# A change to a kernel

A Trainium2 kernel in raw Bass. Each change is traced through the code before it is run; then its result is given, and at the end why.

## The inputs

From the reference program:

~~~python
D_MODEL = 1024
BATCH = 1
SEQ = 256
DEPTH = 2
GRID_W = 64
CTX_LEN = 256
HEAD_DIM = 64
BLOCK = 128
WINDOW = 128
ROPE_BASE = 10000.0
NORM_EPS = 1e-6
NEG_INF = -1e30
N_BRANCH = 4
BRANCH_WIDTH = 256
RW_HEADS = 4
RW_WIDTH = RW_HEADS * HEAD_DIM
RW_DECAY_LORA = 64
RW_AAA_LORA = 64
RW_MV_LORA = 32
RW_GATE_LORA = 128
RW_GN_EPS = 64e-5
SW_HEADS = 4
SW_KV_HEADS = 2
MLA_HEADS = 4
MLA_NOPE = 64
MLA_ROPE = 32
MLA_V = 64
MLA_Q_RANK = 256
MLA_KV_RANK = 128
GA_HEADS = 4
GA_KV_HEADS = 2
D_FF = 3584
N_EXPERTS = 8
TOP_K = 2
D_FF_EXPERT = 3584
MOE_BLOCK = 128
IN_WIDTHS = (4 * RW_WIDTH,
             SW_HEADS * HEAD_DIM, SW_KV_HEADS * HEAD_DIM, SW_KV_HEADS * HEAD_DIM,
             MLA_Q_RANK, MLA_KV_RANK, MLA_ROPE,
             GA_HEADS * HEAD_DIM, GA_KV_HEADS * HEAD_DIM, GA_KV_HEADS * HEAD_DIM,
             N_BRANCH * D_MODEL)
kernel_name = 'hybrid_flow_backbone'
~~~

The reference program's inputs, by name, type and shape:

~~~text
x: float32 [1, 256, 1024]
c: float32 [1, 1024]
ctx: float32 [1, 256, 1024]
c_ctx: float32 [1024]
w_mod: float32 [2, 1024, 6144]
b_mod: float32 [2, 6144]
norm1: float32 [2, 1024]
norm2: float32 [2, 1024]
w_in: float32 [2, 1024, 6560]
w_branch: float32 [2, 4, 256, 1024]
w_out: float32 [2, 1024, 1024]
rw_mu: float32 [2, 2, 1024]
rw_w0: float32 [2, 2, 256]
rw_w1: float32 [2, 2, 256, 64]
rw_w2: float32 [2, 2, 64, 256]
rw_a0: float32 [2, 2, 256]
rw_a1: float32 [2, 2, 256, 64]
rw_a2: float32 [2, 2, 64, 256]
rw_v0: float32 [1, 256]
rw_v1: float32 [1, 256, 32]
rw_v2: float32 [1, 32, 256]
rw_g1: float32 [2, 256, 128]
rw_g2: float32 [2, 128, 256]
rw_k_k: float32 [2, 256]
rw_k_a: float32 [2, 256]
rw_r_k: float32 [2, 256]
rw_ln_w: float32 [2, 256]
rw_ln_b: float32 [2, 256]
sw_sink: float32 [2, 4]
mla_q_norm: float32 [2, 256]
mla_w_uq: float32 [2, 256, 384]
mla_kv_norm: float32 [2, 128]
mla_w_ukv: float32 [2, 128, 512]
ga_q_norm: float32 [2, 64]
ga_k_norm: float32 [2, 64]
ffn_w1: float32 [1, 1024, 3584]
ffn_w3: float32 [1, 1024, 3584]
ffn_w2: float32 [1, 3584, 1024]
moe_router: float32 [1, 1024, 8]
moe_w1: float32 [1, 8, 1024, 3584]
moe_w3: float32 [1, 8, 1024, 3584]
moe_w2: float32 [1, 8, 3584, 1024]
final_norm: float32 [1024]
~~~

## The kernel

This version passes the check below. Parts that the changes do not touch are left out, as marked.

~~~python
import numpy as np
import concourse.bass as bass
from concourse import mybir
from contextlib import ExitStack
P = 128
D = 1024
KD = D // P
CTX = 256
LAT = 256
TOK = CTX + LAT
DEPTH = 2
UW = 2048
# ... lines 13 to 50 left out
for _name, _w in (("ones", 128), ("sel", 2), ("ident", 128), ("heads", 128), ("rot64", 128), ("rot96", 128), ("tri", 128),
                  ("cos64", 256), ("sin64", 256), ("cos96", 256), ("sin96", 256), ("band", 512),
# ... lines 53 to 125 left out
def backbone(nc, wstream, small, vecs, consts, router, xin, out, known):
# ... lines 127 to 129 left out
    with ctx:
# ... lines 131 to 164 left out
        bank = [ctx.enter_context(nc.psum_tensor(f"bank{i}", [P, TOK], F32)) for i in range(8)]
# ... lines 166 to 170 left out
        products = sem("products")
# ... lines 172 to 183 left out
        def C(name, n=128, at=0):
            return cn[:, CN[name] + at:CN[name] + at + n]
        def S(name, at=0, n=128):
# ... lines 187 to 300 left out
        ptg = part("slot_rows", [P, LAT], tile_at(24))
# ... lines 302 to 312 left out
        def _(sp):
# ... lines 314 to 330 left out
                sp.dma_start(moe_slot(s)[0], wstream[DENSE_UNITS + s]).then_inc(moe_loaded[s], 16)
            with sp.Fori(1, EXPERTS * MOE_UNITS // MOE_RING) as i:
                for s in range(MOE_RING):
                    sp.wait_ge(moe_used, MOE_RING * i + (MOE_UNITS + s - MOE_RING + 1))
                    sp.dma_start(moe_slot(s)[0], wstream[MOE_RING * i + (DENSE_UNITS + s)]).then_inc(moe_loaded[s], 16)
            sp.wait_ge(*done("over"))
            again = sp.value_load(over_i[0:1, 0:1], min_val=0, max_val=3)
            def load(first, j, q):
                s = q % MOE_RING
                sp.wait_ge(moe_used, j * MOE_UNITS + ((EXPERTS + 1) * MOE_UNITS + q - MOE_RING + 1))
                sp.dma_start(moe_slot(s)[0], wstream[first + q]).then_inc(moe_loaded[s], 16)
            def first_unit(j):
                e = sp.value_load(over_i[0:1, bass.ds(j + 1, 1)], min_val=0, max_val=EXPERTS - 1)
                return sp.snap(e * MOE_UNITS + DENSE_UNITS)
            first = first_unit(0)
            for q in range(AHEAD):
                load(first, 0, q)
            with sp.If(again > 0):
                with sp.Fori(0, again) as j:
                    first = first_unit(j)
                    for q in range(AHEAD, MOE_UNITS):
                        load(first, j, q)
                    first = first_unit(j + 1)
                    for q in range(AHEAD):
                        load(first, j + 1, q)
            for k in (0, KD // 2):
                sp.wait_ge(*done("final", k + KD // 2 - 1))
                sp.dma_start(out[:, k:k + KD // 2, :], hT[:, k:k + KD // 2, CTX:TOK]).then_inc(out_stored, 16)
            sp.wait_ge(out_stored, 32)
        @block.tensor
        def _(pe):
            def mm(o, lhsT, rhs, first=True, last=True):
                return nc.tensor.matmul(o, lhsT, rhs, start=first, stop=last)
            def three(o, left, right, first, last):
                mm(o, left[0], right[0], first, False)
                mm(o, left[0], right[1], False, False)
                return mm(o, left[1], right[0], False, last)
            half = [0]
            def next_half():
                j = half[0]
                half[0] += 1
                u, cols = half_at(j)
                pe.wait_ge(*done("weights low", j))
                return j, wh[:, j % 4, :], ring_low[:, u % RING, cols]
            def half_done(ins, j, *step):
                u, _ = half_at(j)
                ins.then_inc(*tick(unit_used if j % 2 else products, *step))
                book.same(step, ("used", j))
            def project(o, w, stage, l, cols, width=P):
                high, low = h_parts[stage]
                for k in range(KD):
                    pe.wait_ge(*done("h low", stage, l, k))
                    left = (w[0][:, k * P:k * P + width], w[1][:, k * P:k * P + width])
                    ins = three(o, left, (high[:, k, cols], low[:, k, cols]), k == 0, k == KD - 1)
                return ins
            def mod_row(l, m, b):
                u = MOD_AT[l, m]
                pe.wait_ge(unit_loaded[u % RING], 16 * (u // RING + 1))
                w = ring[:, u % RING, :]
                for k in range(KD):
                    g = k % 4
                    ins = mm(bank[b][32 * g:32 * g + 32, 0:UC], csil[:, k, :], w[:, k * UC:(k + 1) * UC],
                             k < 4, k >= 4)
                ins.then_inc(*tick(unit_used, "mod row product", l, m))
            def mod_turn(l, m, half, b):
                pe.wait_ge(*done("mod row", l, m))
                for c in range(2):
                    at = (half * 2 + c) * P
                    ins = mm(bank[b][:, UC + 2 * c:UC + 2 * c + 2], T(ROWS)[:, at:at + P], C("sel", 2))
                ins.then_inc(*tick(products, "mod product", l, m))
            def first_modulation():
                pe.wait_ge(*done("csil rest"))
                for n in range(EARLY_MODS + 1):
                    if n < EARLY_MODS:
                        if n >= 2:
                            pe.wait_ge(*done("mod row", 0, EARLY_ORDER[n - 2]))
                        mod_row(0, EARLY_ORDER[n], n % 2)
                    if n >= 1:
                        if n >= 3:
                            pe.wait_ge(*done("mod", 0, EARLY_ORDER[n - 3]))
# ... lines 411 to 416 stand in the diff
                    ins = mm(bank[b][:, cols], C("ones"), T(NSQ[tag[0]] + k)[:, cols], k == 0, k == KD - 1)
                if KD - 1 in some:
                    ins.then_inc(*tick(products, "mean square", tag))
            def mean_square_of_sum(tag, cols, b):
                pe.wait_ge(*done("square added", tag, KD - 2))
                mm(bank[b][:, cols], C("ones"), T(NSQ[tag[0]])[:, cols], True, False)
                pe.wait_ge(*done("square", tag, KD - 1))
                mm(bank[b][:, cols], C("ones"), T(NSQ[tag[0]] + KD - 1)[:, cols], False, True)\
                    .then_inc(*tick(products, "mean square", tag))
            def project_two(o, stage, l, *steps):
                halves = [next_half() for _ in range(2)]
                high, low = h_parts[stage]
                for k in range(KD):
                    pe.wait_ge(*done("h low", stage, l, k))
                    at = slice(k * P, (k + 1) * P)
                    for b, (j, *w) in enumerate(halves):
                        ins = three(o[b][:], (w[0][:, at], w[1][:, at]), (high[:, k, :], low[:, k, :]), k == 0, k == KD - 1)
                        if k == KD - 1:
                            half_done(ins, j, *steps[b])
            def rwkv_in(l):
                if l:
                    project_two(bank[0:2], "rwkv", l, *(("f product", l, t) for t in IN_ORDER[0:2]))
                for i, t in enumerate(IN_ORDER):
                    if i >= 2 * l:
                        j, *w = next_half()
                        if i >= 4:
                            pe.wait_ge(*done("f0", l, IN_ORDER[i - 4]))
                        half_done(project(bank[i % 4][:], w, "rwkv", l, slice(0, TOK)), j, "f product", l, t)
                    if i == 2:
                        inner(l)
                    if i == 3:
                        direction(l, 0)
                    if i == 4:
                        kk_sums(l)
                    if i == 5:
                        kk_spread(l)
                        gates_up(l)
                first_gram(l)
                second_decays(l)
            def inner(l):
                pe.wait_ge(small_loaded, 16 * (l + 1))
                pe.wait_ge(const_loaded, 32)
                for k in range(2):
                    pe.wait_ge(*done("shift", l, 6 + k))
                for n, name in enumerate(("w1", "a1", "g1") + (("v1",) if l else ())):
                    wid = 32 if name == "v1" else P
                    for k in range(2):
                        ins = mm(bank[4 + n][0:wid, :], S(name, k * wid, wid), T(Z_ + k), k == 0, k == 1)
                    ins.then_inc(*tick(products, "inner product", l, name))
            def direction(l, d):
                half_rows = slice(0, HD)
                for j in range(2):
                    pe.wait_ge(*done("inner", l, "a1" if j else "w1"))
                    mm(bank[4 + j][:], S("w2", j * P)[half_rows, :], T(TH_)[half_rows, :])\
                        .then_inc(*tick(products, "decay product", l, d, j))
                for j in range(2):
                    pe.wait_ge(*done("inner", l, "v1" if j and l else "g1"))
                    mm(bank[6 + j][:], S("a2", j * P)[half_rows, :], T(AH_)[half_rows, :])\
                        .then_inc(*tick(products, "rate product", l, d, j))
            def second_decays(l):
                half_rows = slice(HD, 2 * HD)
                for j in range(2):
                    pe.wait_ge(*done("f0", l, IN_ORDER[4 + j]))
                    mm(bank[j][:], S("w2", j * P)[half_rows, :], T(TH_)[half_rows, :])\
                        .then_inc(*tick(products, "decay product", l, 1, j))
            def second_rates(l):
                half_rows = slice(HD, 2 * HD)
                for j in range(2):
                    pe.wait_ge(*done("g", l, j))
                    mm(bank[6 + j][:], S("a2", j * P)[half_rows, :], T(AH_)[half_rows, :])\
                        .then_inc(*tick(products, "rate product", l, 1, j))
            def kk_sums(l):
                for j in range(2):
                    pe.wait_ge(*done("decay", l, 0, j))
                    pe.wait_ge(*done("kk square", l, j))
                for j in range(2):
                    for c in range(NCH):
                        ins = mm(bank[4][32 * c:32 * c + 32, j * CH:(j + 1) * CH], C("heads", 32, HD - 16),
                                 T(KDIR_ + j)[:, c * CH:(c + 1) * CH])
                ins.then_inc(*tick(products, "kk sum", l))
# ... lines 497 to 512 left out
            def turn_v(l):
                pe.wait_ge(*done("v", l, 1))
                for c in range(NCH):
                    if c % 2 == 0:
                        pe.wait_ge(*done("rate read", l, 1, c // 2))
                    for j in range(2):
                        ins = nc.tensor.transpose(bank[6 + c // 2][:, (c % 2 * 2 + j) * P:(c % 2 * 2 + j + 1) * P],
                                                  T(V_ + j)[:, c * CH:(c + 1) * CH], C("ident"))
# ... lines 521 to 648 left out
            def solve(l, n):
# ... lines 650 to 653 left out
                if n:
                    last_power(l, n - 1)
                    carry_u0(l, n - 1)
                    pe.wait_ge(*done("C", l, n))
# ... lines 658 to 683 left out
                pe.wait_ge(*(done("W", l, n - 1) if n else done("C", l, 0)))
# ... lines 685 to 703 left out
                for i in range(4):
                    ins = nc.tensor.transpose(bank[2][:, i * P:(i + 1) * P],
                                              (bh(d, i) if i < 2 else kh(d, i - 2))[:, cols], C("ident"))
# ... lines 707 to 732 left out
            def attention_in(l):
                outs, own_cols, lat = attention_products(l), slice(lo(l), TOK), slice(CTX, TOK)
                def product(n):
                    j, *w = next_half()
                    _, _, cols = outs[n]
# ... lines 738 to 740 left out
                def head_sum(j):
                    pe.wait_ge(*done("group end", l, 7))
                    mm(bank[4 + j][:, own_cols], C("heads"), T(Y_ + j)[:, own_cols]).then_inc(*tick(products, "y sum", l, j))
                def head_var(j):
                    pe.wait_ge(*done("y square", l, j))
                    mm(bank[6 + j][:, own_cols], C("heads"), T(TMP_ + j)[:, own_cols])\
                        .then_inc(*tick(products, "y var", l, j))
                def bonus(j):
                    pe.wait_ge(*done("y centred", l, j))
                    pe.wait_ge(*done("bonus in", l, j))
                    mm(bank[4 + j][:, own_cols], C("heads"), T(LW_ + j)[:, own_cols])\
                        .then_inc(*tick(products, "bonus", l, j))
                def norm_sum(n):
                    name, tiles, width = norm_jobs[n]
                    cols = slice(key_only(l, name), TOK)
                    pe.wait_ge(*(done("y root", l, n) if n < 2 else done("k taken", l, n - 2)))
                    for i in range(len(tiles)):
                        pe.wait_ge(*done("prep square", l, n, i))
                        ins = mm(bank[norm_bank[n]][:, cols], C("heads" if width == HD else "ones"),
# ... lines 760 to 778 left out
                def rotate(n):
# ... lines 780 to 792 left out
                    mm(bank[4 + (n + 3) % 4][r, 0:LAT], C("rot96" if n96 else "rot64")[r, r.start:r.stop],
                       T(rope_tile[name] + i)[r, lat]).then_inc(*tick(products, "rotated", l, n))
                both = []
                def values(b):
                    if b == 0:
                        both.extend(next_half() for _ in range(2))
# ... lines 799 to 851 left out
            def attention(l):
                pairs, mods = pairs_of(l), ATTENTION_MODS[l]
                def scores(n):
                    br, q, nk, _, hs = pairs[n]
# ... lines 856 to 865 left out
                    for a in range(0, nk, LAT):
                        masked = band and a == CTX
                        for s, h in enumerate(hs):
                            if br == 1:
                                left, right = T(QC + h)[0:96, q:q + P], T(KC + h)[0:96, a:a + LAT]
                            else:
                                tq, tk = ((SWQ, SWK), None, (GAQ, GAK))[br]
                                half_rows = slice(HD * (h // 2), HD * (h // 2) + HD)
                                left, right = T(tq + h % 2)[half_rows, q:q + P], T(tk)[half_rows, a:a + LAT]
                            ins = mm(bank[2 * (n % 2) + s][:, a:a + LAT], left, right, True, not masked)
                        if masked:
                            for s in range(2):
                                ins = mm(bank[2 * (n % 2) + s][:, a:a + LAT], C("ident"),
                                         C("band", LAT, (q - CTX) // P * LAT), False, True)
                    ins.then_inc(*tick(products, "scores", l, n))
                def head(n):
                    br, q, nk, _, hs = pairs[n]
# ... lines 883 to 894 left out
                def turn(n):
                    for s in range(2):
# ... lines 897 to 899 left out
                        for b in range(pairs[n][2] // P):
                            ins = nc.tensor.transpose(bank[4 + s][:, b * P:(b + 1) * P],
                                                      T(PB[n % 3 * 2 + s])[:, b * P:(b + 1) * P], C("ident"))
# ... lines 903 to 930 left out
            def merge(l):
                cols = slice(lo(l), TOK)
                last = len(pairs_of(l)) - 1
                for cp in range(4):
                    for n in range(8 * cp if cp else 2, 8 * cp + 8):
                        gate_product(l, n)
                    if cp == 0:
                        pe.wait_ge(*done("head out", l, last, 1))
                    both = [next_half() for _ in range(2)]
                    for i in range(8):
                        n = cp * 8 + i
                        if n >= 4:
                            pe.wait_ge(*done("merged", l, n - 4))
                        j, *w = both[i % 2]
                        for k in range(2):
                            y = i // 2 * 2 + k
                            at = slice(y * P, (y + 1) * P)
                            pe.wait_ge(*done("y low", l, y))
                            ins = three(bank[4 + n % 4][:, cols], (w[0][:, at], w[1][:, at]),
                                        (y_high[y // 4][:, y % 4, cols], y_low[:, y, cols]), k == 0, k == 1)
                        if i < 6:
                            ins.then_inc(*tick(products, "branch product", l, n))
                        else:
                            half_done(ins, j, "branch product", l, n)
                def out_products(t, w, some):
                    for k in some:
                        at = slice(k * P, (k + 1) * P)
                        pe.wait_ge(*done("m low", l, k))
                        ins = three(bank[t % 4][:, cols], (w[0][:, at], w[1][:, at]),
                                    (m_high[:, k, cols], m_low[:, k, cols]), k == 0, k == KD - 1)
                    return ins
                pe.wait_ge(*done("gate", l, 31))
                pair = [next_half() for _ in range(2)]
                for t, (j, *w) in enumerate(pair):
                    out_products(t, w, range(KD - 2))
                for t, (j, *w) in enumerate(pair):
                    half_done(out_products(t, w, range(KD - 2, KD)), j, "out product", l, t)
                for t in range(2, KD):
                    j, *w = next_half()
                    if t >= 4:
                        pe.wait_ge(*done("residual", l, 1, t - 4))
                    half_done(out_products(t, w, range(KD)), j, "out product", l, t)
                mean_square_of_sum(("n2", l), cols, 4)
            def dense_ffn(l):
                for p in range(PAIRS):
                    for part_ in range(2):
                        if p == 0 and part_ == 0:
                            project_two(bank[0:2], "ffn", l, ("w1", l, 0), ("w1", l, 1))
                            continue
                        for c in range(2):
                            t = 2 * p + c
                            j, *w = next_half()
                            if t >= 4:
                                pe.wait_ge(*done("silu" if part_ == 0 else "hidden", l, t - 4))
                            ins = project(bank[4 * part_ + t % 4][:], w, "ffn", l, slice(0, TOK))
                            half_done(ins, j, "w1" if part_ == 0 else "w3", l, t)
                def down(k, t, w):
                    at = slice(t * P, (t + 1) * P)
                    return three(bank[t][:], (w[0][:, at], w[1][:, at]), (hid_high[:, k % 4, :], hid_low[:, k, :]),
                                 k == 0, k == FT - 1)
                last = range(FT - 3, FT)
                for k in range(FT - 3):
                    j, *w = next_half()
                    pe.wait_ge(*done("hidden low", l, k))
                    for t in range(KD):
                        if k == 0:
                            pe.wait_ge(*(done("silu", l, FT - 4 + t) if t < 4 else done("hidden", l, FT - 8 + t)))
                        ins = down(k, t, w)
                    half_done(ins, j, "down half", l, k)
                held = {}
                for t in range(KD):
                    for k in last:
                        if t == 0:
                            held[k] = next_half()
                            pe.wait_ge(*done("hidden low", l, k))
                        j, *w = held[k]
                        ins = down(k, t, w)
                        if t == KD - 1:
                            half_done(ins, j, *(("down product", l, t) if k == FT - 1 else ("down half", l, k)))
                    if t < KD - 1:
                        ins.then_inc(*tick(products, "down product", l, t))
            pe.wait_ge(*done("silu c"))
            pe.wait_ge(const_loaded, 16)
            first_modulation()
# ... lines 1015 to 1031 stand in the diff
            ins.then_inc(*tick(products, "logits"))
            for i in range(4):
                for k in range(4):
# ... lines 1035 to 1040 stand in the diff
            mm(bank[6][:, 8:16], C("tri"), picked[:, 1, :], False, True)
            mm(bank[6][:, 16:24], C("ones"), picked[:, 0, :], True, False)
            mm(bank[6][:, 16:24], C("ones"), picked[:, 1, :], False, True).then_inc(*tick(products, "ranks"))
            def gather_tokens(b):
                for k in range(4):
                    for t in range(2):
                        ins = mm(bank[b][:, k * P:(k + 1) * P], ftm[:, t, (4 * b + k) * P:(4 * b + k + 1) * P],
                                 pm[:, 0, t, :], t == 0, t == 1)
                return ins
            def scatter_rows(g):
                for c in range(2):
                    cols = slice((2 * g + c) * P, (2 * g + c + 1) * P)
                    mm(bank[g % 2][:, c * LAT:(c + 1) * LAT], ys[:, cols], ptg[:, :], True, False)
                    ins = mm(bank[g % 2][:, c * LAT:(c + 1) * LAT], yl[:, cols], ptg[:, :], False, True)
                return ins
            def expert_pass(i):
                def by_unit(q, factors, low_done):
                    high, low = moe_high(q), moe_slot(q)[1]
                    for o, left, cols, first, _ in factors:
                        mm(o, left[0], high[:, cols], first, False)
                        mm(o, left[1], high[:, cols], False, False)
                    pe.wait_ge(*low_done)
                    for o, left, cols, _, last in factors:
                        ins = mm(o, left[0], low[:, cols], False, last)
                    return ins.then_inc(*tick(moe_used, "spent", q))
                book.again(moe_used)
                def turn_hidden(p):
                    pe.wait_ge(*in_pass(i, "hidden", p))
                    pe.wait_ge(*(in_pass(i, "hidden low", p - 2) if p >= 2 else in_pass(i - 1, "hidden low", PAIRS - 2 + p)))
                    for c in range(2):
                        ins = nc.tensor.transpose(bank[5 - 3 * (p % 2)][:, c * P:(c + 1) * P],
                                                  ghid[:, p % 2, c * P:(c + 1) * P], C("ident"))
                    ins.then_inc(*tick(e_products, "hidden turned", p))
                def scatter_last(g):
                    if g < 2:
                        pe.wait_ge(*in_pass(i - 1, "y kept", g))
                        pe.wait_ge(*in_pass(i - 1, "gathered low", g))
                    else:
                        pe.wait_ge(*in_pass(i, "added", g - 2))
                    scatter_rows(g).then_inc(*tick(e_products, "scattered", g))
                for p in range(PAIRS):
                    for b in range(2):
                        q = 2 * p + b
                        pe.wait_ge(*(in_pass(i, "high", q) if q >= AHEAD else in_pass(i - 1, "next high", q)))
                        if q == 0:
                            pe.wait_ge(*in_pass(i - 1, "gathered low", 1))
                        if b == 0:
                            pe.wait_ge(*(in_pass(i, "hidden", p - 2) if p >= 2 else in_pass(i - 1, "hidden", PAIRS - 2 + p)))
                        by_unit(q, [(bank[3 + p % 2][:], (xh[:, 4 * b + k, :], xl[:, 4 * b + k, :]),
                                     slice(k * TOK, (k + 1) * TOK), b == 0 and k == 0, b == 1 and k == 3)
                                    for k in range(4)],
                                in_pass(i, "low", q) if q >= AHEAD else in_pass(i - 1, "next low", q))
                    if p:
                        turn_hidden(p - 1)
                    if p == 1:
                        for g in range(2):
                            scatter_last(g)
                    if p == 2:
                        for g in range(2, 4):
                            scatter_last(g)
                    if p == 4:
                        pe.wait_ge(*in_pass(i, "gates picked"))
                        pe.wait_ge(*in_pass(i, "added", 2))
                        for t in range(2):
                            mm(bank[0][:, LAT:LAT + 2], pm[:, 1, t, :], C("ones", 2), t == 0, t == 1)
                        for t in range(2):
                            ins = nc.tensor.transpose(bank[0][:, t * P:(t + 1) * P], pm[:, 0, t, :], C("ident"))
                        ins.then_inc(*tick(e_products, "gates turned"))
                pe.wait_ge(*in_pass(i, "tokens picked"))
                for b in range(2):
                    pe.wait_ge(*(in_pass(i, "added", 3) if b else in_pass(i, "gates kept")))
                    gather_tokens(b).then_inc(*tick(e_products, "gathered", b))
                for q in range(PAIRS):
                    if q == 0:
                        pe.wait_ge(*in_pass(i - 1, "y kept", 0))
                        pe.wait_ge(*in_pass(i - 1, "y kept", 1))
                        pe.wait_ge(*in_pass(i, "hidden low", PAIRS - 3))
                    if q >= PAIRS - 2:
                        pe.wait_ge(*in_pass(i, "hidden low", q))
                    pe.wait_ge(*in_pass(i, "high", 2 * PAIRS + q))
                    by_unit(2 * PAIRS + q,
                            [(bank[6 + n][:], (gh[:, 2 * q + c, :], gl[:, 2 * q + c, :]),
                              slice(c * D + n * 512, c * D + n * 512 + 512), q == 0 and c == 0, q == PAIRS - 1 and c == 1)
                             for c in range(2) for n in range(2)], in_pass(i, "low", 2 * PAIRS + q))
                    if q == 0:
                        turn_hidden(PAIRS - 1)
# ... lines 1127 to 1132 stand in the diff
                gather_tokens(b).then_inc(*tick(products, "first gathered", b))
            with pe.Fori(0, EXPERTS) as i:
                expert_pass(i)
            pe.wait_ge(*done("over"))
            again = pe.value_load(over_i[0:1, 0:1], min_val=0, max_val=3)
            with pe.If(again > 0):
                with pe.Fori(0, again) as j:
                    book.again(e_products)
                    expert_pass(j + EXPERTS)
            for g in range(4):
                if g >= 2:
                    pe.wait_ge(*done("last added", g - 2))
                else:
                    pe.wait_ge(*in_pass(again + (EXPERTS - 1), "y kept", g))
                    pe.wait_ge(*in_pass(again + (EXPERTS - 1), "gathered low", g))
                scatter_rows(g).then_inc(*tick(products, "last scattered", g))
                if g >= 1:
                    mean_square(("final",), slice(CTX, TOK), 2, range(2 * g - 2, 2 * g))
            mean_square(("final",), slice(CTX, TOK), 2, range(6, 8))
        @block.scalar
        def _(act):
            act.dma_start(cn[:, 0:FIRST_CN], consts[:, 0:FIRST_CN]).then_inc(const_loaded, 16)
            def f(o, i, func, **kw):
                return nc.scalar.activation(o, i, func, **kw)
            def own():
                act.wait_ge(scalars, book.reached(scalars))
            def root(o, i, scale, eps, *step):
                f(o, i, ACT.Sqrt, scale=scale, bias=eps).then_inc(*tick(scalars, *step))
            def square(tag, k, cols):
                f(T(NSQ[tag[0]] + k)[:, cols], xT[:, k, cols], ACT.Square).then_inc(*tick(scalars, "square", tag, k))
            def rms_root(tag, cols, b):
                act.wait_ge(*done("mean square", tag))
                root(T(NR[tag[0]])[:, cols], bank[b][:, cols], 1.0 / D, V("eps"), "root", tag)
            def squares(tag, cols, after, b=0, first_weights=None, begin=KD):
                for k in range(KD):
                    act.wait_ge(*done("residual", *after, k))
                    square(tag, k, cols)
                    if k == KD - 2:
                        f(es[:, 3:4], V("eps"), ACT.Sqrt)
                    if tag[0] == "n2" and k < KD // 2:
                        weights_high(LAYER_START[tag[1]] + OUT_AT + k + 5)
                    if k >= begin:
                        weights_high(first_weights + k - begin + 1)
                if tag[0] == "n1":
                    weights_high(first_weights + 2)
                rms_root(tag, cols, b)
            def h_high(stage, l, k, cols):
                high, _ = h_parts[stage]
                f(high[:, k, cols], hT[:, k, cols], ACT.Copy).then_inc(*tick(scalars, "h high", stage, l, k))
            def modulate(l, which, cols_of, stage=None, some=range(KD)):
                for k in some:
                    act.wait_ge(*done("x scaled", (f"n{which}", l), k))
                    act.wait_ge(*done("gains", l, which - 1, k // 2))
                    act.wait_ge(*done("mod", l, EARLY_MODS // 2 + k // 2 if which == 1 else MOD_UNITS - 1))
                    for n, (cols, s) in enumerate(cols_of):
                        ins = f(hT[:, k, cols], hT[:, k, cols], ACT.Identity, scale=gain[:, l, which - 1, k, s:s + 1],
                                bias=modT[:, l, (which - 1) * 24 + k, s:s + 1])
                    ins.then_inc(*tick(scalars, "h", l, which, k))
                    if stage and k > some[0]:
                        act.wait_ge(*done("h", l, which, k - 1))
                        h_high(stage, l, k - 1, slice(0, TOK))
                if stage:
                    act.wait_ge(*done("h", l, which, some[-1]))
                    h_high(stage, l, some[-1], slice(0, TOK))
            split = [0]
            def weights_high(upto):
                while split[0] < upto:
                    j = split[0]
                    split[0] += 1
                    u, cols = half_at(j)
                    act.wait_ge(unit_loaded[u % RING], 16 * (u // RING + 1))
                    if j >= 4:
                        act.wait_ge(*done("used", j - 4))
                    f(wh[:, j % 4, :], ring[:, u % RING, cols], ACT.Copy).then_inc(*tick(scalars, "weights high", j))
            act.wait_ge(vec_loaded, 16)
            f(csil[:, :, 0:2], V("c", 0, 16).rearrange("p (s k) -> p k s", s=2), ACT.Silu).then_inc(*tick(scalars, "silu c"))
            def mod_row(l, m, half, b):
                act.wait_ge(*done("mod row product", l, m))
                f(T(ROWS)[:, half * UC:(half + 1) * UC], bank[b][:, 0:UC], ACT.Copy).then_inc(*tick(scalars, "mod row", l, m))
            def mod_bias(l, m, b):
# ... lines 1213 to 1237 left out
            for l in range(DEPTH):
# ... lines 1239 to 1279 left out
                for i, t in enumerate(IN_ORDER):
# ... lines 1281 to 1293 left out
                    if i == 4:
                        act.wait_ge(*done("kk sum", l))
                        root(T(KDIR_)[:, 0:2 * CH], bank[4][:, 0:2 * CH], 1.0, V("eps_kk"), "kk root", l)
                        f(T(KDIR_ + 1).rearrange("p (g n) -> p g n", n=HD),
                          C("ident").rearrange("p (g n) -> p g n", n=16)[:, :, 0:1].to_broadcast([P, 2 * NCH, HD]),
# ... lines 1299 to 1320 left out
                def across(n):
                    _, second = ends(groups[n][0])
# ... lines 1323 to 1326 left out
                    ins.then_inc(*tick(scalars, "C", l, n))
                def across_second(n):
                    first, _ = ends(groups[n][0])
                    copy(FW[first, 1], by_head(3, 0, first), ("W", "W product"), n)
                def solve(n):
                    _, second = ends(groups[n][0])
# ... lines 1333 to 1381 left out
                def taken(n):
                    dst, width, acols = attention_products(l)[n]
                    act.wait_ge(*done("attention product", l, n))
                    f(T(dst)[0:width, acols], bank[n % 4][0:width, acols], ACT.Copy)\
# ... lines 1386 to 1388 left out
                def norm_squares(n):
                    name, tiles, width = norm_jobs[n]
# ... lines 1391 to 1394 left out
                def norm_root(n):
                    name, tiles, width = norm_jobs[n]
                    ncols = slice(key_only(l, name), TOK)
                    act.wait_ge(*done("prep sum", l, n))
                    root(T(SQ[n])[:, ncols], bank[norm_bank[n]][:, ncols], 1.0 / width, V("eps"), "prep root", l, n)
# ... lines 1400 to 1532 left out
            def expert_pass(i):
# ... lines 1534 to 1544 left out
                def keep_hidden(p):
                    keep(gh[:, 2 * p:2 * p + 2, :],
                         bank[5 - 3 * (p % 2)][:, 0:LAT].rearrange("p (k t) -> p k t", k=2), ("hidden turned", p),
                         "hidden kept", p)
                f(es[:, 2:3], V("eps"), ACT.Silu)
                for p in range(PAIRS):
# ... lines 1551 to 1557 left out
                    if p == 4:
                        act.wait_ge(*in_pass(i, "gates turned"))
                        f(slot_gate, bank[0][:, LAT:LAT + 1], ACT.Copy)
                        keep(ptg[:, :], bank[0][:, 0:LAT], ("gates turned",), "gates kept")
# ... lines 1562 to 1595 left out
        def _(dve):
# ... lines 1597 to 1720 left out
            def running_sums(l, d, j):
# ... lines 1722 to 1724 left out
                for c in range(NCH):
                    cc = slice(c * CH, (c + 1) * CH)
                    ins = vx.tensor_tensor_scan(s[:, cc], C("ones"), w[:, cc], 0.0, ALU.mult, ALU.add)
# ... lines 1728 to 1767 left out
            def carry_across(l, m):
                _, second = ends(groups[m][0])
# ... lines 1770 to 1805 left out
            def mask(name, n=HD, heads=4):
                return C(name, n).unsqueeze(1).to_broadcast([P, heads, n])
# ... lines 1808 to 1826 left out
            def mask_r(l, n):
                up, _ = ways(groups[n][0])
# ... lines 1829 to 1833 left out
            def mask_k(l, n, p):
                up, _ = ways(groups[n][0])
# ... lines 1836 to 1905 left out
            def attention_prep(l):
                at, lat = LAYER_START[l] + ATT_AT, slice(CTX, TOK)
                def norm(n):
                    name, tiles, width = norm_jobs[n]
# ... lines 1910 to 1917 left out
                def rope(n):
# ... lines 1919 to 1923 left out
                    tmp = T(ROPE_AT + n % 4 // 2)[r, n % 2 * LAT:(n % 2 + 1) * LAT]
                    dve.wait_ge(*done("rotated", l, n))
                    vx.tensor_tensor(tmp, bank[4 + (n + 3) % 4][r, 0:LAT], C("sin" + w, LAT)[r, :], ALU.mult)
                    chain(vx.tensor_tensor(t, t, C("cos" + w, LAT)[r, :], ALU.mult))
# ... lines 1928 to 2087 left out
            for n, pick in enumerate((pick1, pick2)):
                chain(vx.reduce_max(top[:, n, :], logit[:], AX.X))
                chain(vx.tensor_tensor(pick[:], logit[:], top[:, n, :].unsqueeze(2).to_broadcast([P, 2, 8]), ALU.is_equal))
                for t in range(2):
                    ins = vx.tensor_tensor_scan(scan8[:, t, :], C("ones", 8), pick[:, t, :], 0.0, ALU.mult, ALU.add)
# ... lines 2093 to 2106 left out
            def pick_tokens(e):
                for t in range(2):
                    ins = vx.tensor_scalar(pm[:, 0, t, :], C("iota", SLOTS), pass_rank[:, t, bass.ds(e, 1)], None,
# ... lines 2110 to 2137 left out
            def count_over():
                chain(vx.tensor_tensor_scan(over[:, 1, :], C("ones", 8), over[:, 0, :], 0.0, ALU.mult, ALU.add))
                chain(vx.tensor_copy(over_f[:, 0:1], over[:, 1, 7:8]))
            def expert_over(j):
# ... lines 2142 to 2149 left out
                chain(vx.tensor_tensor(over[:, 2, :], over[:, 2, :], C("lane8", 8), ALU.mult))
# ... lines 2151 to 2154 left out
            def pick_gates(i):
                dve.wait_ge(*in_pass(i - 1, "gates turned"))
                for t in range(2):
                    ins = vx.tensor_scalar(pm[:, 1, t, :], C("iota", SLOTS), pass_rank[:, t, bass.ds(i, 1)],
                                           pass_gate[:, t, bass.ds(i, 1)], ALU.is_equal, ALU.mult)
                ins.then_inc(*tick(e_vectors, "gates picked"))
            def expert_pass(i, first=False):
# ... lines 2162 to 2167 left out
                def hidden_low(p):
                    dve.wait_ge(*in_pass(i, "hidden kept", p))
                    vx.tensor_tensor(gl[:, 2 * p:2 * p + 2, :],
                                     bank[5 - 3 * (p % 2)][:, 0:LAT].rearrange("p (k t) -> p k t", k=2),
# ... lines 2172 to 2241 left out
def layouts(x, ctx, c, c_ctx, w_mod, b_mod, norm1, norm2, w_in, w_branch, w_out, rw_mu, rw_w0, rw_w1, rw_w2,
# ... lines 2243 to 2247 left out
    def put(tiles):
        nonlocal n
        k, _, w = tiles.shape
# ... lines 2251 to 2344 left out
def constants():
# ... lines 2346 to 2350 left out
    put("ones", np.ones((P, P)))
# ... lines 2352 to 2361 left out
    def angles(rot):
        r = np.repeat(np.arange(LAT // 64, dtype=np.float32), 64)
        q = np.tile(np.arange(64, dtype=np.float32), LAT // 64)
# ... lines 2365 to 2374 left out
    put("cos64", np.tile(np.cos(a), (4, 1)))
# ... lines 2376 to 2378 left out
    put("cos96", np.concatenate([np.ones((HD, LAT)), np.tile(np.cos(a), (2, 1))]))
    put("sin96", np.concatenate([np.zeros((HD, LAT)), np.tile(np.sin(a), (2, 1))]))
# ... lines 2381 to 2383 left out
    q = np.arange(LAT)[:, None]
    k = np.arange(LAT)[None, :]
# ... lines 2386 to 2391 left out
def kernel(**inputs):
# ... lines 2393 to 2397 left out
    for _ in range(2):
# ... lines 2399 to 2401 left out
        out = nc.dram_tensor("out", (P, KD, LAT), F32, kind="ExternalOutput").ap()
# ... lines 2403 to 2405 left out
    return np.ascontiguousarray(got.transpose(2, 1, 0).reshape(1, LAT, D))
~~~

## The check

Each version is built for the chip and then run in the instruction-level simulator with its race detector on. The run must end, and the outputs must be finite and agree with the reference within bounds. A version can fail by a data race, a semaphore race, a deadlock, NaN or inf, wrong values, a read of memory that it has not written, or a refusal by the build. The simulator fills memory that was never written with NaN and refuses most reads of bytes that still belong to an earlier tile.

## Change 1, to the kernel above

~~~diff
--- before.py
+++ after.py
@@ -411,6 +411,9 @@
                         mod_turn(0, EARLY_ORDER[n - 1], (n - 1) % 2, 3 - n % 2)
                     if n == 0:
                         mean_square(("n1", 0), slice(0, TOK), 4)
+            def keep_busy(b, times, width=TOK):
+                for _ in range(times):
+                    mm(bank[b][:, 0:width], C("ones"), C("cos64", width))
             def mean_square(tag, cols, b=0, some=range(KD)):
                 for k in some:
                     pe.wait_ge(*done("square", tag, k))
@@ -1015,17 +1018,22 @@
             for l in range(DEPTH):
                 if l:
                     mean_square_of_sum(("n1", l), slice(0, TOK), 0)
+                if l:
+                    keep_busy(6, 14, LAT)
                 rwkv_in(l)
                 scans(l)
                 attention_in(l)
                 attention(l)
                 merge(l)
                 if l == 0:
+                    keep_busy(6, 14, LAT)
                     dense_ffn(l)
             assert half[0] == len(HALVES), half
             pe.wait_ge(router_loaded, 16)
+            keep_busy(0, 6, LAT)
             for k in range(KD):
                 pe.wait_ge(*done("h", 1, 2, k))
+                keep_busy(0, 1, LAT)
                 for t in range(2):
                     ins = mm(bank[1 + 6 * t][:, 0:8], hT[:, k, CTX + t * P:CTX + (t + 1) * P], router_w[:, k, :],
                              k == 0, k == KD - 1)
@@ -1035,6 +1043,7 @@
                     ins = nc.tensor.transpose(bank[2 + i][:, k * P:(k + 1) * P],
                                               hT[:, i % 2 * 4 + k, CTX + i // 2 * P:CTX + (i // 2 + 1) * P], C("ident"))
                 ins.then_inc(*tick(products, "tokens turned", i))
+            keep_busy(0, 5, LAT)
             pe.wait_ge(*done("picks"))
             mm(bank[6][:, 0:8], C("tri"), picked[:, 0, :])
             mm(bank[6][:, 8:16], C("ones"), picked[:, 0, :], True, False)
@@ -1127,6 +1136,7 @@
                 book.known_next[("pass", e_products.name)] = book.reached(e_products)
             pe.sem_inc(e_products, per_pass(e_products))
             pe.sem_inc(moe_used, MOE_UNITS)
+            keep_busy(0, 4, LAT)
             pe.wait_ge(*done("tokens kept", 3))
             pe.wait_ge(*done("first picked"))
             for b in range(2):
~~~

### Trace

1. Hunks in order.
 - Hunk 1 defines `keep_busy(b, times, width=TOK)`: fp32 matmuls into `bank[b][:, 0:width]` from `C("ones")` and `C("cos64", width)`, with default `first=True, last=True` and no semaphore.
 - Hunk 2 adds `keep_busy(6, 14, LAT)` before `rwkv_in(1)`, the same before `dense_ffn(0)`, `keep_busy(0, 6, LAT)` after `router_loaded`, and one per `k` in the router loop.
 - Hunk 3 adds five matmuls on bank 0 before the wait on `picks`.
 - Hunk 4 adds four on bank 0 before the wait on `tokens kept`.

2. Operands. `ones` is 128 wide, so the stationary is [128,128]. `cos64` is 256 wide and every call passes LAT = 256, so the moving read ends where `cos64` ends. The output is 256 fp32 = 1024 bytes, inside one 2 KiB bank. TOK = 512 is never used. Both operands are in SBUF and the output is in PSUM, which is legal.

3. Is `cos64` loaded by then? PE first waits `const_loaded, 16`, which may not cover it. But `inner(0)`, inside `rwkv_in(0)`, runs `pe.wait_ge(const_loaded, 32)`. The earliest `keep_busy` comes after `merge(0)`, so both loads have landed. No printed line writes `cn` again; its allocation is left out.

4. Bank 6 after `merge(0)`. Earlier contents: branch products in `bank[4 + n % 4]`, with n = 30 the last in bank 6. Could its reader still be running? `out_products` waits `done("m low", l, k)` for k = 0..7. Product n = 30 is cp 3, i 6, the fourth branch's share of tile 6, and `m low` 6 needs that merged tile. `done("gate", l, 31)` is also waited for. The out products use banks 0..3 and the mean square uses bank 4, so ACT's concurrent `rms_root` is not on bank 6. Next, `w3` with t = 2 writes bank 6 on PE with `k == 0` as start. The Trainium skill's TensorE page says MATMULs start and complete in program order, so the later product replaces the filler before its own tick.

5. Bank 6 before `rwkv_in(1)`. The previous contents are down product t = 6. `mean_square_of_sum(("n1", 1), ...)` waits for `square` 7; ACT reaches it only after its waits on `residual` 0..7, so the read of bank 6 has finished. While the fillers run, `rms_root` may read bank 0, a different bank. The next use is `inner`, n = 2, `bank[4 + n]`, start at k = 0; its reader waits for the later `inner product` tick. Closed.

6. Bank 0 at the router. The last use in layer 1 is out product t = 4 (`t % 4`), read by `residual` 4. The `("n2", 1)` mean square again needs `square` 7, hence `residual` 7 and all before it. Its own result is in bank 4. The first six fillers therefore meet no reader.

7. Router loop. Does a filler's start flag break the open logits groups? The groups are in `bank[1 + 6 * t]`, banks 1 and 7, open from k = 0 to 7. By the Trainium skill's PSUM page the clear is limited to the bank written, which is bank 0. First trip, middle trip k = 4 and last trip k = 7 are alike. Does the following `ins.then_inc(*tick(products, "logits"))` still name the logits matmul? `keep_busy` returns nothing and assigns no `ins`, and it precedes the t loop; `ins` is the k = 7, t = 1 product.

8. Hunk 3. Turned tokens are in `bank[2 + i]`, banks 2..5; DVE's logits come from 1 and 7; ranks later go to bank 6. No printed reader touches bank 0 here.

9. Hunk 4 follows `pe.sem_inc(e_products, per_pass(e_products))`. Could this release a bank 0 reader? It satisfies waits on pass i - 1, such as `pick_gates`, which writes `pm`. Bank 0's reader on ACT for gates waits `in_pass(i, "gates turned")`, a tick that comes later. Scattered rows and their `added` readers also belong to pass i. `gather_tokens(0)` then overwrites all four 128-column blocks with start at t = 0, and ticks `first gathered` afterwards. Part of the vector code is left out.

10. Semaphores and deadlock. The fillers neither wait nor increment, so every `tick` count stands and no cycle is added. Values: filler data is always replaced by a start matmul before a signalled read.

11. Weighing. No fault was found. The riskiest access is bank 6 before `rwkv_in(1)`, closed by `pe.wait_ge(*done("square", tag, KD - 1))`, with bank 0 after the `sem_inc` next. The remaining doubt is an unseen reader of those banks. The forecast is a pass.

Verdict before the run: it passes the check (chance of passing: 90 in 100).

### Result

The version passed the check.

## Why change 1 passed

A near version failed with a data race:

~~~text
PsumBankConflict: PSUM bank conflict (core 0): PE WRITE(bank5) and the earlier DVE READ(bank5) both use PSUM bank 5, partitions 0-31, and nothing orders them: the earlier instruction is DVE instruction #448 and engine PE is only synchronized with DVE instructions through #444.
Prior Instruction I-20350 : DVE TensorTensor wait:S[products]>=287 out=[dt.float32@arena_set+1536:[[22528, 128], [1, 256]]] in=[dt.float32@bank5_set:[[512, 128], [1, 256]], dt.float32@cn_set+1026:[[3402, 128], [1, 256]]] op=AluOpType.mult 
[cut]
~~~

From that version to this one:

~~~diff
--- before.py
+++ after.py
@@ -1024,5 +1024,4 @@
                 scans(l)
                 attention_in(l)
-                keep_busy(5, 3, LAT)
                 attention(l)
                 merge(l)
~~~

The easiest place to break was a filler that writes a PSUM bank a DVE or ACT read still uses, because `keep_busy` waits for nothing. Each surviving call sits behind a PE wait that covers the bank's last reader.

Before `rwkv_in(1)`, bank 6 held down product 6. Before the fillers, `mean_square_of_sum` runs `pe.wait_ge(*done("square", tag, KD - 1))`, and ACT squares tile k only after `act.wait_ge(*done("residual", *after, k))`. The residual reads, whose own lines are left out, are therefore over. Out product 4 in bank 0 is closed the same way before the router. Bank 6 before `dense_ffn(0)` rests on `m low`, whose writer is not printed.

The near version also had `keep_busy(5, 3, LAT)` between `attention_in(l)` and `attention(l)`. The message gives a PE write to bank 5 while DVE instruction #448, a multiply of bank 5 by `cn`, is unfinished in PE's view, which reaches only #444. That read is likely `vx.tensor_tensor(tmp, bank[4 + (n + 3) % 4]...` in `rope`. With the call gone, the first scores go to banks 0 to 3; the waits before `turn` writes bank 5 are left out.

The deciding rule comes from the message: two engines on one bank and the same partitions must be ordered. The Trainium skill's PSUM page says the same by bank and quadrant.

On a chip. No chip run of this version is shown, and a pass in the simulator leaves that open.

The trace in hindsight. The forecast was right. Steps 5 and 6 decided it: they followed bank 6 and bank 0 from the last product through the residual read and the square to a wait that PE itself makes. Recounted, the banks hold: product 30 in bank 6, `w3` with t = 2 in bank 6, logits in banks 1 and 7, turned tokens in banks 2 to 5. 

Step 4 rested on the left-out writer of `m low`, and step 9 on left-out vector code. The pass settles, for the simulator's race detector, the doubt of step 11 about an unseen reader of banks 0 and 6. The trace named no fault.

To carry over. When unsignalled filler matmuls are added to a PSUM bank, find that bank's last reader on another engine and the PE wait, direct or through a chain, that covers that very read.
